# A change to a kernel

A Trainium2 kernel in raw Bass. Each change is traced through the code before it is run; then its result is given, and at the end why.

## The inputs

From the reference program:

~~~python
D_MODEL = 1024
BATCH = 1
SEQ = 1024
DEPTH = 1
DEC_BATCH = 8
DEC_SEQ = 8
PAST_LEN = 8192
PAGE_SIZE = 128
N_Q_HEADS = 8
N_KV_HEADS = 2
HEAD_DIM = 64
GQA_GROUP = N_Q_HEADS // N_KV_HEADS
ATT_WIDTH = N_Q_HEADS * HEAD_DIM
KV_WIDTH = N_KV_HEADS * HEAD_DIM
WINDOW = 128
ROPE_THETA = 500000.0
ROT_DIM = HEAD_DIM // 4
POOL_WINDOWS = (2, 4, 8, 16)
POOL_GROUPS = 4
POOL_WIDTH = D_MODEL - ATT_WIDTH
POOL_GROUP_DIM = POOL_WIDTH // POOL_GROUPS
POOL_STATE = 15
MIX_WIDTH = ATT_WIDTH + POOL_WIDTH
IN_WIDTH = ATT_WIDTH + 2 * KV_WIDTH + POOL_WIDTH
N_EXPERTS = 64
TOP_K = 8
N_EXPERT_GROUPS = 8
TOPK_GROUPS = 4
D_EXPERT = 256
D_SHARED = 256
ROUTED_SCALE = 2.5
EXPERT_BLOCK = 128
PLE_DIM = 256
EPS = 1e-6
kernel_name = 'hymba_swa_sink_pool_moe_ple_step'
_drawn_inputs = setup_inputs
def setup_inputs(seed: int = 0) -> dict:
    key = jax.random.key(seed)
    ks = jax.random.split(key, 32)
    def nrm(k, shape, scale):
        return jax.random.normal(k, shape, jnp.float32) * scale
    win = min(WINDOW, PAST_LEN)
    L = DEPTH
    return {
        'x_prompt': nrm(ks[0], (BATCH, SEQ, D_MODEL), 1.0),
        'x_sample': nrm(ks[1], (DEC_BATCH, DEC_SEQ, D_MODEL), 1.0),
        'cache_k': nrm(ks[2], (L, DEC_BATCH, win, N_KV_HEADS, HEAD_DIM), 1.0),
        'cache_v': nrm(ks[3], (L, DEC_BATCH, win, N_KV_HEADS, HEAD_DIM), 1.0),
        'state_pool': nrm(ks[4], (L, DEC_BATCH, POOL_STATE, POOL_WIDTH), 1.0),
        'p_prompt': nrm(ks[5], (L, BATCH, SEQ, PLE_DIM), 1.0),
        'p_sample': nrm(ks[6], (L, DEC_BATCH, DEC_SEQ, PLE_DIM), 1.0),
        'g_mix': 1.0 + nrm(ks[7], (L, D_MODEL), 0.02),
        'w_in': nrm(ks[8], (L, D_MODEL, IN_WIDTH), D_MODEL ** -0.5),
        'attn_sinks': nrm(ks[9], (L, N_Q_HEADS), 1.0),
        'w_pool': nrm(ks[10], (L, POOL_GROUPS, POOL_GROUP_DIM, POOL_GROUP_DIM), POOL_GROUP_DIM ** -0.5),
        'pool_scale': 1.0 + nrm(ks[11], (L, POOL_WIDTH), 0.1),
        'g_att_out': 1.0 + nrm(ks[12], (L, ATT_WIDTH), 0.02),
        'g_pool_out': 1.0 + nrm(ks[13], (L, POOL_WIDTH), 0.02),
        'w_out': nrm(ks[14], (L, MIX_WIDTH, D_MODEL), MIX_WIDTH ** -0.5),
        'g_ffn': 1.0 + nrm(ks[15], (L, D_MODEL), 0.02),
        'w_router': nrm(ks[16], (L, D_MODEL, N_EXPERTS), D_MODEL ** -0.5),
        'router_bias': nrm(ks[17], (L, N_EXPERTS), 0.01),
        'w_exp_gate': nrm(ks[18], (L, N_EXPERTS, D_MODEL, D_EXPERT), D_MODEL ** -0.5),
        'w_exp_up': nrm(ks[19], (L, N_EXPERTS, D_MODEL, D_EXPERT), D_MODEL ** -0.5),
        'w_exp_down': nrm(ks[20], (L, N_EXPERTS, D_EXPERT, D_MODEL), D_EXPERT ** -0.5),
        'w_sh_gate': nrm(ks[21], (L, D_MODEL, D_SHARED), D_MODEL ** -0.5),
        'w_sh_up': nrm(ks[22], (L, D_MODEL, D_SHARED), D_MODEL ** -0.5),
        'w_sh_down': nrm(ks[23], (L, D_SHARED, D_MODEL), D_SHARED ** -0.5),
        'g_ple': 1.0 + nrm(ks[24], (L, D_MODEL), 0.02),
        'w_ple_gate': nrm(ks[25], (L, D_MODEL, D_MODEL), D_MODEL ** -0.5),
        'w_ple_proj': nrm(ks[26], (L, PLE_DIM, D_MODEL), PLE_DIM ** -0.5),
        'g_final': 1.0 + nrm(ks[27], (D_MODEL,), 0.02),
    }
def setup_inputs(seed=0):
    import zlib
    import numpy as np
    out = dict(_drawn_inputs(seed))
    spreads = {}
    factors = {'g_ple': 154.406, 'g_final': 30.096}
    for name, (base, spread) in spreads.items():
        noise = np.random.default_rng([zlib.crc32(name.encode()), seed]).standard_normal(out[name].shape)
        drawn = base * np.exp(spread * noise) if base else spread * noise
        out[name] = jnp.asarray(drawn.astype(out[name].dtype))
    for name, factor in factors.items():
        out[name] = (out[name] * factor).astype(out[name].dtype)
    return out
~~~

## The kernel

This version passes the check below. Parts that the changes do not touch are left out, as marked.

~~~python
from contextlib import ExitStack
import numpy as np
import concourse.bass as bass
from concourse import mybir
F32 = mybir.dt.float32
F32R = mybir.dt.float32r
BF16 = mybir.dt.bfloat16
I32 = mybir.dt.int32
U32 = mybir.dt.uint32
ALU = mybir.AluOpType
ACT = mybir.ActivationFunctionType
AX = mybir.AxisListType
P = 128
D = 1024
SEQ = 1024
PROMPT_TILES = SEQ // P
SEQS = 8
STEPS = 8
NS = SEQS * STEPS
TILES = PROMPT_TILES + 1
SAMPLE = PROMPT_TILES
LAST_PROMPT = PROMPT_TILES - 1
PAST = 8192
HEADS, KV_HEADS, HD = 8, 2, 64
GROUP = HEADS // KV_HEADS
# ... lines 26 to 28 left out
IN_W = ATT + 2 * KV + POOL
# ... lines 30 to 36 left out
KC = D // P
E = 64
EG = 8
TOP = 8
TOP_GROUPS = 4
FE = 256
FC = FE // P
ROUTED_SCALE = 2.5
PLE = 256
# ... lines 46 to 48 left out
CAP = 212
ROUNDS = -(-(SEQ + NS) // CAP)
BLK = (P, CAP - P)
OVER_ROW = E * CAP
SPARE_ROW = OVER_ROW + (SEQ + NS) * TOP
# ... lines 54 to 60 left out
class Chain:
    def __init__(self, eng, sem):
        self.eng, self.sem, self.n = eng, sem, 0
    def did(self, ins):
        ins.then_inc(self.sem, 1)
        self.n += 1
    def wait(self):
        self.eng.wait_ge(self.sem, self.n)
    def clear(self):
        self.wait()
        self.eng.sem_clear(self.sem)
        self.n = 0
def rstd(own, pool, dst, src, width, half, ready):
    own.did(pool.tensor_scalar(dst, src, 1.0 / width, EPS, ALU.mult, ALU.add))
    own.wait()
    pool.tensor_tensor(dst, dst, half, ALU.pow).then_inc(ready, 1)
def build(nc, a, o, c):
# ... lines 78 to 80 left out
    with ExitStack() as ctx:
        def sb(name, shape, dt=F32):
            return ctx.enter_context(nc.sbuf_tensor(name, shape, dt))
        keep = dict(
            resid=sb("resid", [P, TILES, D]),
            ident=sb("ident", [P, P]),
            w_big=sb("w_big", [P, KC * IN_W]),
            raw_g=sb("raw_g", [P, KC, FE]), raw_u=sb("raw_u", [P, KC, FE]), raw_d=sb("raw_d", [P, FC, D]),
            place=sb("place", [P, E + 3, TILES]),
            **{n: ctx.enter_context(nc.semaphore(n)) for n in ("g_ld", "u_ld", "d_ld", "router_ld", "output_ld", "passed")},
        )
        mixer(nc, a, o, c, keep, o_dram)
        keep |= dict(
            w8=sb("w8", [P, TILES, TOP]),
            slots=sb("slots", [P, TILES * TOP], I32),
# ... lines 96 to 101 stand in the diff
                for part in ("hi", "lo"):
                    name = f"{part}_{m}"
                    keep[name] = split.enter_context(nc.sbuf_tensor(name, keep[f"raw_{m}"].shape, F32R))
                    keep[f"{part}_set_{m}"] = ctx.enter_context(nc.semaphore(f"{part}_set_{m}"))
# ... lines 106 to 108 left out
def router_weights(a, c, keep):
# ... lines 110 to 116 left out
    at, views = 0, {}
    for name, n, src, split in parts:
# ... lines 119 to 123 left out
def split_hi(act, keep, name, m, part):
    raw, hi = keep[f"raw_{name}"], keep[f"hi_{name}"]
    n = raw.shape[1] // HI_PARTS[name]
    w = slice(part * n, (part + 1) * n)
    act.activation(hi[:, w, :], raw[:, w, :], ACT.Copy).then_inc(keep[f"hi_set_{name}"], 1)
def split_lo(dve, keep, name, m):
    raw, hi, lo = keep[f"raw_{name}"], keep[f"hi_{name}"], keep[f"lo_{name}"]
    dve.wait_ge(keep[f"hi_set_{name}"], HI_PARTS[name] * (m + 1))
    dve.tensor_tensor(lo[:], raw[:], hi[:].bitcast(F32), ALU.subtract).then_inc(keep[f"lo_set_{name}"], 1)
def mixer(nc, a, o, c, keep, o_dram):
    resid, ident = keep["resid"], keep["ident"]
    with ExitStack() as ctx:
        def sb(name, shape, dt=F32):
            return ctx.enter_context(nc.sbuf_tensor(name, shape, dt))
        def sem(name):
            return ctx.enter_context(nc.semaphore(name))
# ... lines 140 to 184 left out
        X = [ctx.enter_context(nc.psum_tensor(f"X{i}", [P, 512], F32)) for i in range(2)]
# ... lines 186 to 190 left out
        ident_set, zeroed, sumsq, xs_ready, x_tr, x_ev, z_done, zq_ev, zk_ev = (sem(n) for n in (
# ... lines 192 to 197 left out
        proj_done, added = ([sem(f"{n}{half}") for half in range(2)] for n in ("proj_done", "added"))
# ... lines 199 to 205 left out
        def _(sp):
# ... lines 207 to 260 left out
            for b in range(SEQS):
                for g in range(KV_HEADS):
                    dst = mix[b * STEPS:(b + 1) * STEPS, g * GROUP * HD:(g + 1) * GROUP * HD]
# ... lines 264 to 454 left out
        def _(act):
            def square_sum(t, n, src):
                after(act, xs_ready, t)
                after(act, mix_sq, 2 * t - 2)
                act.activation(junk[0:n, :], src, ACT.Square, accum_out=st[0:n, 0:1]).then_inc(sumsq, 1)
# ... lines 460 to 537 left out
        def _(dve):
# ... lines 539 to 565 left out
            def q_copy(t, n):
                dve.wait_ge(qk_tr, t + 1)
                dst, src = qT[:].rearrange("p j q -> p (j q)")[:, 0:GROUP * n], X[0][:, 0:GROUP * n]
                if n != P:
                    dst = dst.rearrange("p (b j s) -> p j b s", j=GROUP, s=STEPS)
                    src = src.rearrange("p (j b s) -> p j b s", j=GROUP, s=STEPS)
# ... lines 572 to 682 left out
            dve.wait_ge(zeroed, 4)
# ... lines 684 to 686 left out
def router(nc, a, c, keep, rows_dram, y_dram):
    resid, ident, place, w8, slots, rounds, y_row = (
        keep[n] for n in ("resid", "ident", "place", "w8", "slots", "rounds", "y_row"))
    LAST = TILES - 1
    with ExitStack() as ctx:
        def sb(name, shape, dt=F32):
            return ctx.enter_context(nc.sbuf_tensor(name, shape, dt))
        def sem(name):
            return ctx.enter_context(nc.semaphore(name))
        w_r, s_gate, s_up, s_down, g_ffn, bias, tri_f, iota_e, valid = (
            router_weights(a, c, keep)[n][0] for n in (
                "w_r", "s_gate", "s_up", "s_down", "g_ffn", "bias", "tri_f", "iota_e", "valid"))
        tri = sb("tri", [P, P], BF16)
        ones = sb("ones", [P, P], BF16)
        row = sb("row2", [P, D])
        colT = sb("colT2", [P, KC, P])
# ... lines 703 to 708 stand in the diff
        score = sb("score", [P, E])
        biased = sb("biased", [P, E])
        top2 = sb("top2", [P, EG, 8])
# ... lines 712 to 719 left out
        idx8 = sb("idx8", [P, TILES, TOP])
        pos8 = sb("pos8", [P, TILES, TOP])
        hot = sb("hot", [P, TOP, E])
        prod = sb("prod", [P, TOP, E])
        maskf = sb("maskf", [P, E])
        maskb = sb("maskb", [P, E], BF16)
        sofar = sb("sofar", [P, E], BF16)
        pe_pos = sb("pe_pos", [P, E])
        sel8 = sb("sel8", [P, TOP])
# ... lines 729 to 734 stand in the diff
        X = [ctx.enter_context(nc.psum_tensor(f"RX{i}", [P, 512], F32)) for i in range(2)]
        R, G, U, C = (ctx.enter_context(nc.psum_tensor(n, [P, 512], F32)) for n in ("RR", "RG", "RU", "RC"))
        Y = [ctx.enter_context(nc.psum_tensor(f"RY{i}", [P, 512], F32)) for i in range(2)]
        sumsq, row_ready, row_st, x_tr, x_ev, r_done, g_done, u_done, e_ready, s_ready, h_ready, y_done = (
            sem(n) for n in ("sumsq2", "row_ready", "row_st", "x_tr2", "x_ev2", "r_done", "g_done", "u_done",
                             "e_ready", "s_ready", "h_ready2", "y_done2"))
# ... lines 741 to 752 stand in the diff
                sp.dma_start(rows_dram[bass.ds(at, P)], row[:]).then_inc(row_st, 16)
            sp.wait_ge(row_st, 16 * TILES)
            sp.wait_ge(rounds_known, 1)
            n_rounds = sp.value_load(rounds[0:1, 0:1], min_val=1, max_val=ROUNDS)
            with sp.If(n_rounds > 1):
                whole = (Y_ROWS - OVER_ROW) // P
                with sp.Fori(0, whole) as i:
                    at = sp.snap(i * P + OVER_ROW)
                    sp.dma_start(y_dram[bass.ds(at, P)], zero[:]).then_inc(cleared, 16)
# ... lines 762 to 765 left out
        def _(pool):
# ... lines 767 to 771 left out
            pool.memset(half[:], -0.5).then_inc(consts, 1)
            pool.wait_ge(consts, 1)
            norm(0)
            pool.memset(ones[:], 1.0).then_inc(consts, 1)
            pool.memset(sofar[:], 0.0).then_inc(consts, 1)
            pool.memset(place[:, E:E + 3, :], 0.0).then_inc(consts, 1)
            pool.memset(zero[:], 0.0).then_inc(consts, 1)
# ... lines 779 to 784 stand in the diff
                pe.wait_ge(row_ready, t + 1)
                after(pe, x_ev, 2 * t)
                for b in range(2):
                    for k in range(4):
                        ins = pe.transpose(X[b][:, k * P:(k + 1) * P], row[:, (4 * b + k) * P:(4 * b + k + 1) * P],
                                           ident[:])
                    ins.then_inc(x_tr, 1)
            def tile(t, following):
                pe.wait_ge(x_ev, 2 * t + 2)
# ... lines 794 to 808 left out
                pe.matmul(C[:, 0:E], ones[:], sofar[:], start=False, stop=True).then_inc(count_done, 1)
# ... lines 810 to 818 left out
            pe.wait_ge(consts, 5)
            tile(0, lambda: transposes(1))
            with pe.Fori(1, LAST) as t:
                tile(t, lambda: transposes(t + 1))
# ... lines 823 to 830 stand in the diff
                after(act, row_ready, t)
                act.activation(junk[:], resid[:, t, :], ACT.Square, accum_out=st[:, 0:1]).then_inc(sumsq, 1)
            def col_copy(t):
                for b in range(2):
                    act.wait_ge(x_tr, 2 * t + b + 1)
                    act.activation(colT[:, 4 * b:4 * b + 4, :], X[b][:].rearrange("p (k q) -> p k q", k=4),
                                   ACT.Copy).then_inc(x_ev, 1)
            def tile(t, following):
# ... lines 839 to 841 left out
                act.activation(sg[:, 0, :], G[:, 0:FC * P], ACT.Sigmoid).then_inc(e_ready, 1)
                following()
            def following(t, two):
                act.wait_ge(u_done, t + 1)
                col_copy(t + 1)
# ... lines 847 to 857 stand in the diff
                tile(t, lambda: following(t, True))
            tile(LAST - 1, lambda: following(LAST - 1, False))
            tile(LAST, lambda: None)
        @block.vector
        def _(dve):
            own = Chain(dve, dve_own)
            def norm(t):
# ... lines 865 to 867 left out
                dve.scalar_tensor_tensor(out=row[:].rearrange("p (k q) -> p q k", k=KC),
                                         in0=resid[:, t, :].rearrange("p (q k) -> p q k", k=KC), scalar=st[:, 2:3],
                                         in1=g_ffn.rearrange("p (q k) -> p q k", k=KC),
                                         op0=ALU.mult, op1=ALU.mult).then_inc(row_ready, 1)
# ... lines 872 to 932 left out
            def places(t):
                dve.wait_ge(count_done, t + 1)
# ... lines 935 to 942 left out
            def shared(t):
# ... lines 944 to 947 left out
                dve.tensor_tensor(hid[:].rearrange("p f q -> p (f q)"), sg[:, 1, :], U[:, 0:FC * P],
                                  ALU.mult).then_inc(h_ready, 1)
            def tile(t, then):
# ... lines 951 to 954 left out
                for half in range(2):
                    dve.wait_ge(y_done, 2 * t + half + 1)
                    w = slice(half * 512, (half + 1) * 512)
                    dve.tensor_tensor(resid[:, t, w], Y[half][:], resid[:, t, w], ALU.add).then_inc(y_added, 1)
                then()
                own.clear()
            dve.wait_ge(keep["router_ld"], 16 * 9)
            norm(0)
            for name in "gu":
                split_lo(dve, keep, name, 0)
            dve.wait_ge(consts, 5)
# ... lines 966 to 1028 stand in the diff
                        idx8[:, t, :].rearrange("p (k e) -> p k e", e=1).broadcast_to([P, TOP, E]), ALU.is_equal))
                    own.wait()
                    hot_sum(shift[:], sel8[:])
                    own.did(dve.tensor_scalar(v8[:], pos8[:, t, :], CAP + 0.5, None, ALU.is_gt))
                    own.wait()
                    own.did(dve.tensor_tensor(sel8[:], sel8[:], v8[:], ALU.mult))
                    own.wait()
                    own.did(dve.tensor_tensor(row_of[:, t * TOP:(t + 1) * TOP], row_of[:, t * TOP:(t + 1) * TOP],
                                              sel8[:], ALU.add))
# ... lines 1038 to 1044 stand in the diff
def experts(nc, a, c, keep, rows_dram, y_dram):
    ident, place, rounds, y_row = (keep[n] for n in ("ident", "place", "rounds", "y_row"))
    raw = dict(g=keep["raw_g"], u=keep["raw_u"], d=keep["raw_d"])
    ld = dict(g=keep["g_ld"], u=keep["u_ld"], d=keep["d_ld"])
    with ExitStack() as ctx:
        def sb(name, shape, dt=F32):
            return ctx.enter_context(nc.sbuf_tensor(name, shape, dt))
        def sem(name):
            return ctx.enter_context(nc.semaphore(name))
        hi = {m: keep[f"hi_{m}"] for m in "gud"}
        lo = {m: keep[f"lo_{m}"] for m in "gud"}
        x_hi = sb("x_hi", [P, KC, CAP], F32R)
        x_lo = sb("x_lo", [P, KC, CAP], F32R)
        h_hi = sb("h_hi", [P, FC, CAP], F32R)
        h_lo = sb("h_lo", [P, FC, CAP], F32R)
        rows = sb("rows", [P, 2, D])
# ... lines 1061 to 1072 stand in the diff
        GU = [ctx.enter_context(nc.psum_tensor(f"GU{i}", [P, 512], F32)) for i in range(2)]
        T = [ctx.enter_context(nc.psum_tensor(f"T{i}", [P, 512], F32)) for i in range(4)]
# ... lines 1075 to 1085 stand in the diff
        NH = E + 3
        block = ctx.enter_context(nc.Block())
        def each_round(eng, body):
            n = eng.value_load(rounds[0:1, 0:1], min_val=1, max_val=ROUNDS)
# ... lines 1090 to 1092 left out
        def _(sp):
            def load(e, m):
                for name, w in (("g", "w_exp_gate"), ("u", "w_exp_up"), ("d", "w_exp_down")):
                    src = a[w][0][bass.ds(e, 1)]
                    src = (src.rearrange("e (f p) d -> p (e f) d", p=P) if name == "d" else
# ... lines 1098 to 1115 stand in the diff
            pool.memset(warm[:], 0.0).then_inc(pool_on, 1)
            def one_round(r):
                with pool.Fori(0, NL) as k:
                    pool_after(pool, keep["passed"], idx_ready, r * NL + k + 2)
                    pool_after(pool, keep["passed"], x_tr, 4 * (r * NJ + k) + 1)
                    for b in range(2):
# ... lines 1122 to 1124 left out
                        ).then_inc(rows_ld, 16)
# ... lines 1126 to 1128 left out
        def _(pe):
# ... lines 1130 to 1133 left out
            def make_list(j, h, rows_read):
                pe.wait_ge(hot_ready, h + 1)
                pe.wait_ge(idx_ready, j + 1)
                pe.wait_ge(x_lo_ev, rows_read)
# ... lines 1138 to 1141 left out
                ins.then_inc(l_done, 1)
            def transposes(j, gathered):
                pe.wait_ge(rows_ld, 32 * gathered)
                for i in range(4):
                    bank = T[i]
                    if i == 0:
                        pe.wait_ge(x_lo_ev, 4 * j + 1)
# ... lines 1149 to 1153 left out
                    ins.then_inc(x_tr, 1)
# ... lines 1155 to 1174 left out
            def down_block(m, b, counts):
                for half in range(2):
                    q = 2 * b + half
                    rows_b = slice(b * P, b * P + BLK[b])
                    cols = slice(half * 512, (half + 1) * 512)
                    pe.wait_ge(y_ev, 4 * m + q + 1)
                    for f in range(FC):
                        if q == 0:
                            pe.wait_ge(h_ready, 2 * m + f + 1)
# ... lines 1184 to 1190 stand in the diff
                transposes(r * NJ, r * NL + 1)
                make_list(r * NL + 1, r * NH + 1, 4 * r * NJ + 5)
                with pe.Fori(0, E) as n:
                    pe.wait_ge(x_lo_ev, 4 * (r * NJ + n) + 5)
                    gate_up(r * E + n)
                    make_list(r * NL + n + 2, r * NH + n + 2, 4 * (r * NJ + n) + 5)
                    transposes(r * NJ + n + 1, r * NL + n + 2)
# ... lines 1198 to 1200 left out
        def _(act):
            def x_parts(j):
                for i in range(4):
                    act.wait_ge(x_tr, 4 * j + i + 2)
                    act.activation(x_hi[:, 2 * i:2 * i + 2, :], T[i][:, 0:2 * CAP].rearrange(
                        "p (k q) -> p k q", k=2), ACT.Copy).then_inc(x_hi_ev, 1)
# ... lines 1207 to 1214 stand in the diff
                act.activation(y[0:BLK[b], b, half * 512:(half + 1) * 512], Y[half][0:BLK[b], :],
                               ACT.Copy).then_inc(y_ev, 1)
            def store(first, m, b):
                at = act.snap(first + b * P)
                act.wait_ge(y_ev, 4 * m + 2 * b + 4)
                act.dma_start(y_dram[bass.ds(at, BLK[b])], y[0:BLK[b], b, :]).then_inc(y_st, 16)
            def one_round(r):
                x_parts(r * NJ)
                with act.Fori(0, E) as n:
                    m = r * E + n
                    j = r * NJ + n + 1
                    first = act.value_load(y_row[0:1, bass.ds(m, 1)], min_val=0, max_val=SPARE_ROW)
                    act.activation(warm[:], warm[:], ACT.Sigmoid).then_inc(warmed, 1)
                    act.wait_ge(ld["g"], 16 * m + 32)
                    act.wait_ge(g_used, m + 1)
                    split_hi(act, keep, "g", m + 1, 0)
                    for f in range(FC):
                        act.wait_ge(gu_done, 2 * m + f + 1)
                        act.activation(sig[:, f, :], GU[f][:, 0:CAP], ACT.Sigmoid).then_inc(sig_ready, 1)
                    x_parts(j)
                    act.wait_ge(ld["u"], 16 * m + 32)
                    split_hi(act, keep, "u", m + 1, 0)
                    act.wait_ge(y_st, 32 * m + 16)
# ... lines 1238 to 1244 left out
                    act.wait_ge(ld["d"], 16 * m + 32)
# ... lines 1246 to 1250 left out
        def _(dve):
            own = Chain(dve, dve_own)
            def one_hot(j, e):
                dve.wait_ge(l_done, j + 1)
                dve.tensor_tensor(hot[:, :, 0:CAP],
# ... lines 1256 to 1260 left out
                                  ALU.is_equal).then_inc(hot_ready, 1)
            def to_index(j):
                dve.wait_ge(l_done, j + 2)
                own.did(dve.tensor_reduce(idx_f[:], L.rearrange("p (b a) -> p b a", a=2), AX.X, ALU.add))
                own.wait()
                dve.tensor_copy(idx[:], idx_f[:]).then_inc(idx_ready, 1)
            def x_parts(j):
                for i in range(4):
                    w = slice(2 * i, 2 * i + 2)
                    dve.wait_ge(x_hi_ev, 4 * j + i + 1)
                    dve.tensor_tensor(x_lo[:, w, :], T[i][:, 0:2 * CAP].rearrange("p (k q) -> p k q", k=2),
                                      x_hi[:, w, :].bitcast(F32), ALU.subtract).then_inc(x_lo_ev, 1)
            def hidden(m, f):
# ... lines 1274 to 1276 left out
                own.did(dve.tensor_tensor(h2[:, f, :], h1[:, f, :], GU[f][:, CAP:2 * CAP], ALU.mult))
                own.wait()
                own.did(dve.tensor_copy(h_hi[:, f, :], h2[:, f, :]))
                own.wait()
                dve.tensor_tensor(h_lo[:, f, :], h2[:, f, :], h_hi[:, f, :].bitcast(F32),
                                  ALU.subtract).then_inc(h_ready, 1)
            dve.sem_inc(l_done, 1)
# ... lines 1284 to 1295 stand in the diff
                one_hot(r * NL + 1, 1)
                x_parts(r * NJ)
                to_index(r * NL + 1)
                one_hot(r * NL + 2, 2)
                own.clear()
                with dve.Fori(0, E) as n:
                    m = r * E + n
                    following = dve.snap(n + 3)
# ... lines 1304 to 1312 left out
                dve.wait_ge(hot_ready, NH * r + NH)
                dve.wait_ge(rows_ld, 32 * NL * r + 32 * NL)
# ... lines 1315 to 1317 left out
def output_weights(keep):
    return (keep["w_big"][:, 0:KC * D].rearrange("p (k n) -> p k n", k=KC),
            keep["w_big"][:, KC * D:KC * D + PLE // P * D].rearrange("p (f n) -> p f n", f=PLE // P))
def output(nc, a, o, keep, y_dram):
    resid, ident, w8, slots = (keep[n] for n in ("resid", "ident", "w8", "slots"))
    LAST = TILES - 1
    with ExitStack() as ctx:
        def sb(name, shape, dt=F32):
            return ctx.enter_context(nc.sbuf_tensor(name, shape, dt))
# ... lines 1327 to 1333 stand in the diff
        idx = sb("idx_k", [P, TOP], I32)
        wk = sb("wk", [P, TOP])
        ple_t = sb("ple_t", [P, PLE])
        row = sb("row4", [P, D])
        colT = sb("colT4", [P, KC, P])
        pT = sb("pT", [P, PLE // P, P])
# ... lines 1340 to 1343 left out
        st = sb("st4", [P, 8])
        half = sb("half4", [P, 1])
        X = [ctx.enter_context(nc.psum_tensor(f"OX{i}", [P, 512], F32)) for i in range(2)]
# ... lines 1347 to 1354 stand in the diff
                             "out_ready", "out_st"))
        y_ld = [sem(f"y_ld{k}") for k in range(TOP)]
        dve_own = sem("dve_own_output")
        pool_own, rstd_ready, fin_ready = sem("pool_own_output"), sem("rstd_ready4"), sem("fin_ready")
# ... lines 1359 to 1369 stand in the diff
                sp.dma_start(o["y_prompt"][0][bass.ds(at, P)], out[:]).then_inc(out_st, 16)
            sp.wait_ge(out_ready, TILES)
            sp.dma_start(o["y_sample"].rearrange("b s d -> (b s) d"), out[0:NS, :]).then_inc(out_st, 16)
            sp.wait_ge(out_st, 16 * TILES)
        @block.gpsimd
        def _(pool):
            pool.memset(ple[NS:P, SAMPLE, :], 0.0).then_inc(zeroed, 1)
            pool.wait_ge(zeroed, 1)
            pool.memset(half[:], -0.5).then_inc(zeroed, 1)
            n_rounds = pool.value_load(keep["rounds"][0:1, 0:1], min_val=1, max_val=ROUNDS)
            def gathers(t):
                pool_after(pool, keep["passed"], added, TOP * t)
                pool.tensor_copy(idx[:], slots[:, bass.ds(t * TOP, TOP)]).then_inc(idx_ready, 1)
                pool.tensor_copy(wk[:], w8[:, t, :]).then_inc(wk_ready, 1)
                pool_after(pool, keep["passed"], idx_ready, t + 1)
                for several, table in ((n_rounds < 2, y_dram[0:OVER_ROW, :]), (n_rounds > 1, y_dram[:, :])):
                    with pool.If(several):
                        for k in range(TOP):
                            pool.indirect_dma_start(
                                out=yk[:, k, :], out_offset=None, in_=table,
# ... lines 1390 to 1396 stand in the diff
            own = Chain(pool, pool_own)
            pool.wait_ge(zeroed, 2)
            def norm_in(t):
                pool_after(pool, keep["passed"], sumsq, t + 1)
# ... lines 1401 to 1420 left out
        def _(pe):
# ... lines 1422 to 1427 left out
            def transposes(t):
                pe.wait_ge(row_ready, t + 1)
                after(pe, x_ev, 2 * t)
                for b in range(2):
# ... lines 1432 to 1434 left out
                    ins.then_inc(x_tr, 1)
            def tile(t, last=False):
                pe.wait_ge(x_ev, 2 * t + 2)
# ... lines 1438 to 1447 left out
                for half in range(2):
                    for f in range(PLE // P):
                        ins = pe.matmul(J[half][:], pT[:, f, :], w_proj[:, f, half * 512:(half + 1) * 512],
                                        start=(f == 0), stop=(f == PLE // P - 1))
                    ins.then_inc(j_done, 1)
                if not last:
                    ple_transposes(t + 1)
            ple_transposes(0)
            transposes(0)
            pe.wait_ge(keep["output_ld"], 16 * 2)
            tile(0)
            with pe.Fori(1, LAST) as t:
                tile(t)
            tile(LAST, last=True)
        @block.scalar
        def _(act):
            def square_sum(t):
                act.wait_ge(added, TOP * t + TOP)
                act.activation(junk[:], resid[:, t, :], ACT.Square, accum_out=st[:, 0:1]).then_inc(sumsq, 1)
            def p_copy(t):
                act.wait_ge(p_tr, t + 1)
                act.activation(pT[:].rearrange("p f q -> p (f q)"), XP[:, 0:PLE], ACT.Copy).then_inc(p_ev, 1)
            def col_copy(t):
                act.wait_ge(x_tr, 2 * t + 1)
                act.activation(colT[:, 0:4, :], X[0][:].rearrange("p (k q) -> p k q", k=4),
                               ACT.Copy).then_inc(x_ev, 1)
# ... lines 1474 to 1492 left out
        def _(dve):
            own = Chain(dve, dve_own)
            def gather_sum(t, ks):
                if ks[0] == 0:
                    dve.wait_ge(wk_ready, t + 1)
                for k in ks:
                    dve.wait_ge(y_ld[k], 16 * (t + 1))
                    if k:
                        dve.wait_ge(added, TOP * t + k)
                    dve.scalar_tensor_tensor(out=resid[:, t, :], in0=yk[:, k, :], scalar=wk[:, k:k + 1],
                                             in1=resid[:, t, :], op0=ALU.mult, op1=ALU.add).then_inc(added, 1)
            def norm(t):
                dve.wait_ge(rstd_ready, t + 1)
                dve.scalar_tensor_tensor(out=row[:].rearrange("p (k q) -> p q k", k=KC),
                                         in0=resid[:, t, :].rearrange("p (q k) -> p q k", k=KC), scalar=st[:, 1:2],
                                         in1=g_ple[:].rearrange("p (q k) -> p q k", k=KC),
                                         op0=ALU.mult, op1=ALU.mult).then_inc(row_ready, 1)
            def col_copy(t):
                dve.wait_ge(x_tr, 2 * t + 2)
                dve.tensor_copy(colT[:, 4:8, :], X[1][:].rearrange("p (k q) -> p k q", k=4)).then_inc(x_ev, 1)
            def inject(t):
                for half in range(2):
# ... lines 1515 to 1519 left out
                    dve.tensor_tensor(resid[:, t, w], resid[:, t, w], inj[:, w], ALU.add).then_inc(injected, 1)
            def finish(t):
                dve.wait_ge(fin_ready, t + 1)
                after(dve, out_st, 16 * t)
                dve.scalar_tensor_tensor(out=out[:], in0=resid[:, t, :], scalar=st[:, 5:6], in1=g_fin[:],
                                         op0=ALU.mult, op1=ALU.mult).then_inc(out_ready, 1)
            def following(t, between):
                gather_sum(t, range(0, TOP // 2))
                between()
# ... lines 1529 to 1535 stand in the diff
            with dve.Fori(1, LAST) as t:
                following(t + 1, lambda: finish(t - 1))
                inject(t)
                own.clear()
# ... lines 1540 to 1542 left out
def constants():
# ... lines 1544 to 1567 left out
    src, dst = np.arange(P)[:, None], np.arange(P)[None, :]
# ... lines 1569 to 1589 left out
    tok = np.zeros((P, TILES, 2))
# ... lines 1591 to 1620 left out
~~~

## The check

Each version is built for the chip and then run in the instruction-level simulator with its race detector on. The run must end, and the outputs must be finite and agree with the reference within bounds. A version can fail by a data race, a semaphore race, a deadlock, NaN or inf, wrong values, a read of memory that it has not written, or a refusal by the build. The simulator fills memory that was never written with NaN and refuses most reads of bytes that still belong to an earlier tile.

## Change 1, to the kernel above

~~~diff
--- before.py
+++ after.py
@@ -96,6 +96,8 @@
             rounds=sb("rounds", [1, 1], I32),
             y_row=sb("y_row", [1, ROUNDS * E], I32),
             fill=sb("fill", [1, ROUNDS * E], I32),
+            iota1=sb("iota1", [P, CAP], BF16), tok=sb("tok", [P, TILES, 2], BF16),
+            ple=sb("ple", [P, TILES, PLE]),
         )
         with ExitStack() as split:
             for m in "gud":
@@ -703,6 +705,8 @@
         junk = sb("junk2", [P, D], BF16)
         st = sb("st2", [P, 4])
         half = sb("half2", [P, 1])
+        iota1_f = sb("iota1_f", [P, CAP])
+        tok_f = sb("tok_f", [P, TILES, 2])
         zero = sb("zero", [P, D])
         sg = sb("sg", [P, 2, 2 * P])
         hid = sb("hid", [P, FC, P])
@@ -729,6 +733,7 @@
         sums = sb("sums", [P, 2])
         tmp = sb("tmp", [P, 2, TILES * TOP])
         top = sb("top", [1, 2])
+        limits = sb("limits", [1, 2, ROUNDS - 1])
         cnt = sb("cnt", [1, 6, E])
         one_f = sb("one_f", [1, P])
         shift = sb("shift", [P, E])
@@ -741,12 +746,15 @@
         y_added, mask_ready, placed, consts, count_done = (
             sem(n) for n in ("y_added", "mask_ready", "placed", "consts2", "count_done"))
         shift_ready, rounds_known, cleared = sem("shift_ready"), sem("rounds_known"), sem("cleared")
+        list_ld = sem("list_ld")
         dve_own, pool_own, rstd_ready = sem("dve_own_router"), sem("pool_own_router"), sem("rstd_ready2")
         block = ctx.enter_context(nc.Block())
         @block.sync
         def _(sp):
             sp.dma_start(keep["raw_d"][:], a["w_exp_down"][0, 0].rearrange("(f p) d -> p f d", p=P)).then_inc(
                 keep["d_ld"], 16)
+            sp.dma_start(iota1_f[:], c["iota1"]).then_inc(list_ld, 16)
+            sp.dma_start(tok_f[:], c["tok"]).then_inc(list_ld, 16)
             with sp.Fori(0, TILES) as t:
                 at = sp.snap(t * P)
                 sp.wait_ge(row_ready, t + 1)
@@ -779,6 +787,10 @@
             pool.wait_ge(consts, 5)
             with pool.Fori(1, TILES) as t:
                 norm(t)
+            pool.wait_ge(list_ld, 32)
+            own.did(pool.tensor_copy(keep["iota1"][:], iota1_f[:]))
+            own.did(pool.tensor_copy(keep["tok"][:], tok_f[:]))
+            own.wait()
         @block.tensor
         def _(pe):
             def transposes(t):
@@ -823,8 +835,11 @@
             tile(LAST, lambda: None)
             pe.wait_ge(placed, TILES)
             pe.matmul(C[0:1, 0:E], ones[:, 0:1], sofar[:], start=True, stop=True).then_inc(count_done, 1)
-            pe.wait_ge(shift_ready, 1)
-            pe.matmul(C[:, 0:E], one_f[:], cnt[:, 5, :], start=True, stop=True).then_inc(count_done, 1)
+            pe.wait_ge(rounds_known, 1)
+            n_rounds = pe.value_load(rounds[0:1, 0:1], min_val=1, max_val=ROUNDS)
+            with pe.If(n_rounds > 1):
+                pe.wait_ge(shift_ready, 1)
+                pe.matmul(C[:, 0:E], one_f[:], cnt[:, 5, :], start=True, stop=True).then_inc(count_done, 1)
         @block.scalar
         def _(act):
             def square_sum(t):
@@ -847,11 +862,12 @@
                 if two:
                     square_sum(t + 2)
             square_sum(0)
-            for name in "gu":
+            for name in "gud":
                 act.wait_ge(keep[f"{name}_ld"], 16)
                 for part in range(HI_PARTS[name]):
                     split_hi(act, keep, name, 0, part)
-            square_sum(1)
+                if name == "u":
+                    square_sum(1)
             col_copy(0)
             tile(0, lambda: following(0, True))
             with act.Fori(1, LAST - 1) as t:
@@ -966,63 +982,66 @@
             own.did(dve.tensor_copy(tri[:], tri_f))
             own.wait()
             norm(1)
+            split_lo(dve, keep, "d", 0)
             tile(0, lambda: norm(2))
             with dve.Fori(1, LAST - 1) as t:
                 tile(t, lambda: norm(t + 2))
             tile(LAST - 1, lambda: None)
             tile(LAST, lambda: None)
+            row_of = tmp[:, 0, :]
+            limit, passed_by = limits[:, 0, :], limits[:, 1, :]
+            own.did(dve.scalar_tensor_tensor(out=row_of, in0=idx8[:].rearrange("p t k -> p (t k)"), scalar=float(CAP),
+                                             in1=pos8[:].rearrange("p t k -> p (t k)"), op0=ALU.mult, op1=ALU.add))
+            own.did(dve.tensor_scalar(limit, iota_e[0:1, 1:ROUNDS], float(CAP), 0.5, ALU.mult, ALU.add))
+            own.did(dve.memset(keep["fill"][:, E:ROUNDS * E], CAP))
+            own.did(dve.tensor_scalar(y_row[:, 0:E], iota_e[0:1, :], float(CAP), None, ALU.mult))
+            own.wait()
+            own.did(dve.tensor_scalar(row_of, row_of, -1.0, None, ALU.add))
             count, more, upto, first, flag, base = (cnt[:, i, :] for i in range(6))
             dve.wait_ge(count_done, TILES + 1)
             own.did(dve.tensor_copy(count, C[0:1, 0:E]))
-            own.did(dve.memset(keep["fill"][:, E:ROUNDS * E], CAP))
-            own.did(dve.memset(one_f[:], 1.0))
             own.wait()
+            own.did(dve.tensor_reduce(top[:, 0:1], count, AX.X, ALU.max))
             own.did(dve.tensor_copy(keep["fill"][:, 0:E], count))
-            own.did(dve.tensor_reduce(top[:, 0:1], count, AX.X, ALU.max))
-            own.did(dve.tensor_scalar(more, count, CAP + 0.5, None, ALU.is_gt))
-            own.did(dve.memset(top[:, 1:2], 1.0))
             own.wait()
-            own.did(dve.tensor_scalar(tmp[0:1, 0, 0:1], top[:, 0:1], CAP + 0.5, None, ALU.is_gt))
-            for r in range(2, ROUNDS):
-                own.wait()
-                own.did(dve.tensor_tensor(top[:, 1:2], top[:, 1:2], tmp[0:1, 0, 0:1], ALU.add))
-                own.did(dve.tensor_scalar(flag, count, r * CAP + 0.5, None, ALU.is_gt))
-                own.wait()
-                own.did(dve.tensor_scalar(tmp[0:1, 0, 0:1], top[:, 0:1], r * CAP + 0.5, None, ALU.is_gt))
-                own.did(dve.tensor_tensor(more, more, flag, ALU.add))
+            own.did(dve.tensor_scalar(passed_by, limit, top[:, 0:1], None, ALU.is_lt))
             own.wait()
-            own.did(dve.tensor_tensor(top[:, 1:2], top[:, 1:2], tmp[0:1, 0, 0:1], ALU.add))
-            own.did(dve.tensor_tensor_scan(upto, one_f[:, 0:E], more, 0.0, ALU.mult, ALU.add))
+            own.did(dve.tensor_reduce(top[:, 1:2], passed_by, AX.X, ALU.add))
             own.wait()
-            dve.tensor_copy(rounds[:], top[:, 1:2]).then_inc(rounds_known, 1)
-            own.did(dve.tensor_tensor(first, upto, more, ALU.subtract))
-            own.wait()
-            own.did(dve.tensor_scalar(first, first, float(CAP), float(OVER_ROW - SPARE_ROW), ALU.mult, ALU.add))
-            own.did(dve.tensor_scalar(y_row[:, 0:E], iota_e[0:1, :], float(CAP), None, ALU.mult))
-            own.wait()
-            for r in range(1, ROUNDS):
-                own.did(dve.tensor_scalar(flag, more, r - 0.5, None, ALU.is_gt))
-                own.did(dve.tensor_scalar(base, first, float((r - 1) * CAP), None, ALU.add))
-                own.wait()
-                own.did(dve.tensor_tensor(base, base, flag, ALU.mult))
-                own.wait()
-                own.did(dve.tensor_scalar(y_row[:, r * E:(r + 1) * E], base, float(SPARE_ROW), None, ALU.add))
-                own.wait()
-            own.did(dve.scalar_tensor_tensor(out=base, in0=iota_e[0:1, :], scalar=-float(CAP), in1=first,
-                                             op0=ALU.mult, op1=ALU.add))
-            own.wait()
-            dve.tensor_scalar(base, base, float(SPARE_ROW - CAP), None, ALU.add).then_inc(shift_ready, 1)
-            dve.wait_ge(count_done, TILES + 2)
-            own.did(dve.tensor_copy(shift[:], C[:, 0:E]))
-            row_of = tmp[:, 0, :]
-            own.did(dve.scalar_tensor_tensor(out=row_of, in0=idx8[:].rearrange("p t k -> p (t k)"), scalar=float(CAP),
-                                             in1=pos8[:].rearrange("p t k -> p (t k)"), op0=ALU.mult, op1=ALU.add))
-            own.wait()
-            own.did(dve.tensor_scalar(row_of, row_of, -1.0, None, ALU.add))
+            dve.tensor_scalar(rounds[:], top[:, 1:2], 1.0, None, ALU.add).then_inc(rounds_known, 1)
             own.clear()
             dve.wait_ge(rounds_known, 1)
             n_rounds = dve.value_load(rounds[0:1, 0:1], min_val=1, max_val=ROUNDS)
             with dve.If(n_rounds > 1):
+                own.did(dve.tensor_scalar(more, count, CAP + 0.5, None, ALU.is_gt))
+                own.did(dve.memset(one_f[:], 1.0))
+                own.wait()
+                for r in range(2, ROUNDS):
+                    own.did(dve.tensor_scalar(flag, count, r * CAP + 0.5, None, ALU.is_gt))
+                    own.wait()
+                    own.did(dve.tensor_tensor(more, more, flag, ALU.add))
+                    own.wait()
+                own.did(dve.tensor_tensor_scan(upto, one_f[:, 0:E], more, 0.0, ALU.mult, ALU.add))
+                own.wait()
+                own.did(dve.tensor_tensor(first, upto, more, ALU.subtract))
+                own.wait()
+                own.did(dve.tensor_scalar(first, first, float(CAP), float(OVER_ROW - SPARE_ROW), ALU.mult, ALU.add))
+                own.wait()
+                for r in range(1, ROUNDS):
+                    own.did(dve.tensor_scalar(flag, more, r - 0.5, None, ALU.is_gt))
+                    own.did(dve.tensor_scalar(base, first, float((r - 1) * CAP), None, ALU.add))
+                    own.wait()
+                    own.did(dve.tensor_tensor(base, base, flag, ALU.mult))
+                    own.wait()
+                    own.did(dve.tensor_scalar(y_row[:, r * E:(r + 1) * E], base, float(SPARE_ROW), None, ALU.add))
+                    own.wait()
+                own.did(dve.scalar_tensor_tensor(out=base, in0=iota_e[0:1, :], scalar=-float(CAP), in1=first,
+                                                 op0=ALU.mult, op1=ALU.add))
+                own.wait()
+                dve.tensor_scalar(base, base, float(SPARE_ROW - CAP), None, ALU.add).then_inc(shift_ready, 1)
+                dve.wait_ge(count_done, TILES + 2)
+                own.did(dve.tensor_copy(shift[:], C[:, 0:E]))
+                own.wait()
                 for t in range(TILES):
                     own.did(dve.tensor_tensor(
                         hot[:], iota_e.rearrange("p (a e) -> p a e", a=1).broadcast_to([P, TOP, E]),
@@ -1038,7 +1057,7 @@
                 own.clear()
             own.did(dve.tensor_tensor(
                 tmp[:, 1, :].rearrange("p (t k) -> p t k", k=TOP), row_of.rearrange("p (t k) -> p t k", k=TOP),
-                valid.rearrange("p (t k) -> p t k", k=1).broadcast_to([P, TILES, TOP]), ALU.mult))
+                valid[:].rearrange("p (t k) -> p t k", k=1).broadcast_to([P, TILES, TOP]), ALU.mult))
             own.wait()
             own.did(dve.tensor_copy(slots[:], tmp[:, 1, :]))
             own.wait()
@@ -1061,12 +1080,9 @@
         y = sb("y", [P, 2, D])
         sig = sb("sig", [P, FC, CAP])
         h1 = sb("h1", [P, FC, CAP])
-        h2 = sb("h2", [P, FC, CAP])
+        h2 = sig
         hot = sb("hot_slots", [P, TILES, 2 * P], BF16)
-        iota1_f = sb("iota1_f", [P, CAP])
-        iota1 = sb("iota1", [P, CAP], BF16)
-        tok_f = sb("tok_f", [P, TILES, 2])
-        tok = sb("tok", [P, TILES, 2], BF16)
+        iota1, tok = keep["iota1"], keep["tok"]
         idx = sb("idx", [P, 2], I32)
         idx_f = sb("idx_f", [P, 2])
         warm = sb("warm", [1, 2])
@@ -1075,11 +1091,13 @@
         Y = [ctx.enter_context(nc.psum_tensor(f"Y{i}", [P, 512], F32)) for i in range(2)]
         L = T[3][:, 2 * CAP:2 * CAP + 4]
         lo_set = {m: keep[f"lo_set_{m}"] for m in "gud"}
-        consts, hot_ready, l_done, idx_ready, rows_ld, x_tr, x_hi_ev, x_lo_ev = (
-            sem(n) for n in ("consts3", "hot_ready", "l_done", "idx_ready", "rows_ld", "x_tr3", "x_hi_ev", "x_lo_ev"))
+        hot_ready, l_done, idx_ready, rows_ld, x_tr, x_hi_ev, x_lo_ev = (
+            sem(n) for n in ("hot_ready", "l_done", "idx_ready", "rows_ld", "x_tr3", "x_hi_ev", "x_lo_ev"))
         g_used, gu_done, sig_ready, h_ready, y_done, y_ev, y_st = (
             sem(n) for n in ("g_used", "gu_done", "sig_ready", "h_ready3", "y_done3", "y_ev", "y_st"))
-        act_passed, warmed = sem("act_passed"), sem("warmed")
+        act_passed, warmed, gate_ld, gate_passed = (sem(n) for n in ("act_passed", "warmed", "gate_ld", "gate_passed"))
+        gate_w = a["w_ple_gate"][0].rearrange("(p k) n -> p (k n)", k=KC)
+        GATE_PIECE = KC * D // E
         dve_own, pool_on = sem("dve_own_experts"), sem("pool_on")
         NJ = E + 1
         NL = E + 2
@@ -1098,18 +1116,26 @@
                            src.rearrange("e (p k) f -> p (e k) f", k=KC))
                     sp.wait_ge(lo_set[name], m + 1)
                     sp.dma_start(raw[name][:], src).then_inc(ld[name], 16)
-            sp.dma_start(iota1_f[:], c["iota1"]).then_inc(y_st, 16)
-            sp.dma_start(tok_f[:], c["tok"]).then_inc(consts, 16)
+            sp.dma_start(output_weights(keep)[1], a["w_ple_proj"][0].rearrange("(f p) d -> p f d", p=P)).then_inc(
+                y_st, 16)
+            ple = keep["ple"]
+            for dst, src in ((ple[:, 0:PROMPT_TILES, :], a["p_prompt"][0, 0].rearrange("(t p) d -> p t d", p=P)),
+                             (ple[0:NS, SAMPLE, :], a["p_sample"][0].rearrange("b s d -> (b s) d"))):
+                sp.dma_start(dst, src).then_inc(keep["output_ld"], 16)
+            sp.wait_ge(rows_ld, 32)
             def one_round(r):
                 with sp.Fori(0, E - 1) as n:
                     e = sp.snap(n + 1)
+                    at = sp.snap(n * GATE_PIECE)
                     load(e, r * E + n)
+                    sp.dma_start(keep["w_big"][:, bass.ds(at, GATE_PIECE)], gate_w[:, bass.ds(at, GATE_PIECE)]).then_inc(
+                        gate_ld, 16)
                 load(0, r * E + (E - 1))
+                last = slice((E - 1) * GATE_PIECE, E * GATE_PIECE)
+                sp.dma_start(keep["w_big"][:, last], gate_w[:, last]).then_inc(gate_ld, 16)
+                sp.wait_ge(gate_ld, 16 * E * r + 16 * E)
+                sp.sem_inc(gate_passed, 1)
             each_round(sp, one_round)
-            sp.dma_start(output_weights(keep)[0],
-                         a["w_ple_gate"][0].rearrange("(p k) n -> p k n", k=KC)).then_inc(keep["output_ld"], 16)
-            sp.dma_start(output_weights(keep)[1],
-                         a["w_ple_proj"][0].rearrange("(f p) d -> p f d", p=P)).then_inc(keep["output_ld"], 16)
         @block.gpsimd
         def _(pool):
             pool.memset(hot[:, :, CAP:2 * P], 0.0).then_inc(pool_on, 1)
@@ -1184,7 +1210,6 @@
                         ins = three(Y[half][0:BLK[b], :], (h_hi[:, f, rows_b], h_lo[:, f, rows_b]),
                                     (hi["d"][:, f, cols], lo["d"][:, f, cols]), f == 0, f == FC - 1)
                     ins.then_inc(y_done, counts if half else 1)
-            pe.wait_ge(consts, 16)
             pe.wait_ge(pool_on, 1)
             def one_round(r):
                 make_list(r * NL, r * NH, 4 * r * NJ + 1)
@@ -1207,8 +1232,6 @@
             act.sem_inc(x_tr, 1)
             act.sem_inc(y_ev, 1)
             act.wait_ge(pool_on, 2)
-            act.wait_ge(ld["d"], 16)
-            split_hi(act, keep, "d", 0, 0)
             def copy_out(m, q):
                 b, half = divmod(q, 2)
                 act.wait_ge(y_done, 4 * m + q + 1)
@@ -1284,12 +1307,6 @@
             dve.sem_inc(idx_ready, 1)
             dve.sem_inc(x_lo_ev, 1)
             dve.sem_inc(y_ev, 1)
-            dve.wait_ge(consts, 16)
-            dve.wait_ge(y_st, 16)
-            own.did(dve.tensor_copy(iota1[:], iota1_f[:]))
-            own.did(dve.tensor_copy(tok[:], tok_f[:]))
-            own.clear()
-            split_lo(dve, keep, "d", 0)
             def one_round(r):
                 one_hot(r * NL, 0)
                 to_index(r * NL)
@@ -1327,7 +1344,7 @@
         def sem(name):
             return ctx.enter_context(nc.semaphore(name))
         w_gate, w_proj = output_weights(keep)
-        ple = sb("ple", [P, TILES, PLE])
+        ple = keep["ple"]
         g_ple = sb("g_ple", [P, D])
         g_fin = sb("g_fin", [P, D])
         yk = sb("yk", [P, TOP, D])
@@ -1347,8 +1364,8 @@
         XP = ctx.enter_context(nc.psum_tensor("OXP", [P, 512], F32))
         J = [ctx.enter_context(nc.psum_tensor(f"OJ{i}", [P, 512], F32)) for i in range(2)]
         G = [ctx.enter_context(nc.psum_tensor(f"OG{i}", [P, 512], F32)) for i in range(2)]
-        w_ld, zeroed, idx_ready, wk_ready, added, sumsq, row_ready, x_tr, x_ev = (
-            sem(n) for n in ("w_ld4", "zeroed4", "idx_ready4", "wk_ready", "added4", "sumsq4", "row_ready4", "x_tr4",
+        g_ld, zeroed, idx_ready, wk_ready, added, sumsq, row_ready, x_tr, x_ev = (
+            sem(n) for n in ("g_ld4", "zeroed4", "idx_ready4", "wk_ready", "added4", "sumsq4", "row_ready4", "x_tr4",
                              "x_ev4"))
         p_ready, p_tr, p_ev, j_done, g_done, g_ready, injected, fin_sq, out_ready, out_st = (
             sem(n) for n in ("p_ready4", "p_tr", "p_ev", "j_done", "g_done4", "g_ready", "injected", "fin_sq",
@@ -1359,11 +1376,8 @@
         block = ctx.enter_context(nc.Block())
         @block.sync
         def _(sp):
-            sp.dma_start(g_ple[:], a["g_ple"][0:1, :].broadcast_to([P, D])).then_inc(w_ld, 16)
-            sp.dma_start(ple[:, 0:PROMPT_TILES, :], a["p_prompt"][0, 0].rearrange("(t p) d -> p t d", p=P)).then_inc(
-                w_ld, 16)
-            sp.dma_start(ple[0:NS, SAMPLE, :], a["p_sample"][0].rearrange("b s d -> (b s) d")).then_inc(w_ld, 16)
-            sp.dma_start(g_fin[:], a["g_final"].rearrange("(a d) -> a d", a=1).broadcast_to([P, D])).then_inc(w_ld, 16)
+            sp.dma_start(g_ple[:], a["g_ple"][0:1, :].broadcast_to([P, D])).then_inc(g_ld, 16)
+            sp.dma_start(g_fin[:], a["g_final"].rearrange("(a d) -> a d", a=1).broadcast_to([P, D])).then_inc(g_ld, 16)
             with sp.Fori(0, PROMPT_TILES) as t:
                 at = sp.snap(t * P)
                 sp.wait_ge(out_ready, t + 1)
@@ -1390,7 +1404,7 @@
                                 in_offset=bass.IndirectOffsetOnAxis(ap=idx[:, k:k + 1], axis=0)).then_inc(y_ld[k], 16)
             def ple_inputs(t):
                 if isinstance(t, int) and t == 0:
-                    pool.wait_ge(w_ld, 16 * 4)
+                    pool.wait_ge(keep["output_ld"], 16 * 2)
                 else:
                     pool_after(pool, keep["passed"], p_tr, t)
                 pool.tensor_copy(ple_t[:], ple[:, t, :]).then_inc(p_ready, 1)
@@ -1529,7 +1543,7 @@
                 gather_sum(t, range(TOP // 2, TOP))
                 norm(t)
                 col_copy(t)
-            following(0, lambda: dve.wait_ge(w_ld, 16 * 4))
+            following(0, lambda: dve.wait_ge(g_ld, 16 * 2))
             following(1, lambda: None)
             inject(0)
             own.clear()
~~~

### Trace

1. Hunks, in order.
- `keep` gains `iota1`, `tok` (bf16) and `ple` [P, 9, 256].
- The router gains `iota1_f`, `tok_f`, `limits` [1,2,5] (ROUNDS = ceil(1088/212) = 6) and semaphore `list_ld`. SP loads the two lists and Pool casts them after its norms.
- PE's shift matmul into `C` moves under `If(n_rounds > 1)`.
- Act and DVE split expert 0's `d` weights in the router.
- DVE's count arithmetic is rewritten, with the overflow part moved into its `If`.
- Experts drops `consts` and the local lists and sets `h2 = sig`. SP loads `w_proj`, `ple` and 64 gate pieces into `w_big`, with `gate_ld` and `gate_passed`.
- Output uses `keep["ple"]`, renames `w_ld` to `g_ld`, and waits `output_ld` 32 for `ple`.

2. Does SBUF hold it in experts? Bytes per partition: resid 36864, ident 512, w_big 40960, three raw 24576, place 2412, w8 and slots 576, rounds 4, y_row and fill 3072; running 108976. New iota1 424, tok 36, ple 9216: 118652. Six hi/lo tensors at 8192: 167804. Local: x_hi and x_lo 13568, h_hi and h_lo 3392, rows and y 16384, sig and h1 3392, hot 4608, idx, idx_f and warm 24: 41368. Total 209172. The Trainium skill gives about 208 KiB usable, 212992. That leaves 3820 bytes, more than a few 32-byte roundings of small tensors use. The printed lines list every one of these allocations. Router locals that are printed come to about 28 KB over 167804, with a few small ones left out. Output only swaps its own `ple` for the kept one.

3. Lists. SP issues two DMAs, each +16 on `list_ld`; Pool waits 32, the full sum, before reading. `own.did` twice, then `own.wait()`. `own` and the body of `norm` are left out. The casts come after the last norm on the same engine. Values up to 212 are exact in bf16. The readers are in the next block. The old experts code also wrote freshly reallocated bytes at once (`sp.dma_start(iota1_f[:]...)`, the `hot` memset) under that same block boundary, so completion before experts rests on the block's end plus Pool's own wait.

4. Can the early `d` split deadlock? SP's first instruction loads `raw_d` with `d_ld` 16. Act: square_sum(0), g, u, square_sum(1), then d after `d_ld` 16, then col_copy(0). DVE: norm(0), lo g, lo u, norm(1), `split_lo(d)`, tile(0). Norm(1) needs the square sum that Act issues before d. `split_lo` waits `hi_set_d` at HI_PARTS times 1, which Act supplies without needing tile 0. No cycle. The removed experts lines made the same increments, so the `m + 1` waits later keep their counts. `HI_PARTS["d"]` is left out; the new loop issues exactly that many parts.

5. Count arithmetic. `row_of` is now read from `idx8` and `pos8` before the `count_done` wait. Was that wait ordering a same-engine read after write? The Trainium skill says Vector program order is not enough. `tile` ends with `own.clear()`, which waits for the chain. The writers in `places` are partly left out, but `hot_sum` in the overflow code feeds `sel8` under a following `own.wait()`, so its results run on that chain. This closes on `own.clear()`, as far as printed.

6. Values. `limit` = iota 1..5 times 212 plus 0.5 = 212.5 … 1060.5, shape [1,5] against `limits[:, 0, :]`. `own.wait()` stands before `row_of - 1` and before `limit` is read. `count` is copied from `C`, waited, then reduced to `top[:,0:1]`, waited, compared with `is_lt`, waited, summed, waited, plus 1. A maximum of 150 gives 0+1 = 1; 300 gives 1+1 = 2, as the old additions did. `rounds` is int32, written with `rounds_known`. SP, PE and DVE each wait on it before `value_load`.

7. The branches. With one round, `y_row[:, E:]` stays unwritten. Act's `value_load(y_row[0:1, bass.ds(m, 1)])` has m = r*64+n, at most 63 then, all written from `iota_e`. `fill` is still filled whole. PE skips its branch exactly when DVE skips the `shift_ready` increment and the `TILES + 2` wait, since all read the same `rounds`. In the taken branch: `more`, `one_f`, waited; each `flag` is waited before and after use; scan, `first`, `base`, waited; then `shift_ready`, matmul, copy, `own.wait()`. The chain is cleared before the `If` and at its end, so the Python count is 0 on both paths. PE's overwrite of `C` follows DVE's `count` copy through `rounds_known`.

8. `h2 = sig`. Does Act overwrite `sig[:, f, :]` while DVE still reads `h2`? For m=0, DVE makes h1 (lines left out), h2 over sig, `h_hi`, then `h_lo`, whose completion increments `h_ready`. PE's `down_block` waits `h_ready` 2m+f+1, that is 1 and 2, in its first pass. Its call is in left-out lines of the trip. Gate_up(1) comes on the next PE trip, raises `gu_done` 3 and 4, and only then does Act write `sig` for m=1. At m=63 of a round the same chain runs. So the last reader, `h_lo`, is ahead of the write. Writing h2 in place after h1 needs h1 complete, which h2's own input demands also.

9. `y_st`. The `w_proj` DMA replaces iota's as the first 16. Act waits `32 * m + 16`: at m=0, 16, when no store has been issued; at m=1, 48 = 16 + two stores. Each wait needs every increment issued so far, so no partial sums from different DMAs can pass it. `w_proj` is therefore landed by m=0.

10. `sp.wait_ge(rows_ld, 32)`: the first gathers need `idx_ready` 2 and `x_tr` 1. These come from DVE, PE and Act with their priming increments and with `pool_on`, none from SP. The next gathers wait `x_tr` 5, after PE has consumed the first at 32. No hang, and 32 means both gathers landed.

11. `w_big`. Columns: IN_W = 1280, 8·1280 = 10240. Gate fills 0..8191, `w_proj` 8192..10239; disjoint and exact. GATE_PIECE = 8192/64 = 128: n=0 covers 0..127, n=62 covers 7936..8063, `last` 8064..8191. The `p (k n)` order equals the old `p k n` view. `gate_ld` reaches 1024 per round and SP waits 1024(r+1), so a second round rewrites only after the first landed. Nobody waits on `gate_passed`, which harms nothing. Are router views still needed here? The printed experts lines take only `iota1`, `tok` and `place`, all in `keep`.

12. Output. `output_ld` gets 2 × 16 from the `ple` loads; Pool and PE wait 32. PE's weights are covered instead by SP's `gate_ld` wait and Act's `y_st` wait in the previous block. The memset touches partitions 64..127 of tile 8, the DMA 0..63. `g_ld` receives 32 and DVE waits 32 before `norm(0)`. A left-out use of `w_ld` cannot be checked.

13. No printed line fails. The riskiest access is Act's new write of `sig` against DVE's `h2` read, closed by `pe.wait_ge(h_ready, 2 * m + f + 1)` ahead of the next gate_up. Next come the SBUF margin of 3820 bytes and the early `row_of` read. A pass is the forecast.

Verdict before the run: it passes the check (chance of passing: 82 in 100).

### Result

The version passed the check.

## Why change 1 passed

A near version was refused by the build:

~~~text
AssertionError: ran out of SBUF while allocating tensor h2 (dt.float32[128, 2, 212]); need 1696B, have 0B (base=229344, top=229344)
  line 1631, in kernel: build(nc, a, o, c)
  line 109, in build: experts(nc, a, c, keep, rows_dram, y_dram)
  line 1083, in experts: h2 = sb("h2", [P, FC, CAP])
  line 1070, in sb: return ctx.enter_context(nc.sbuf_tensor(name, shape, dt))
~~~

From that version to this one (the hunks that bear on the fault; 6 others are left out):

~~~diff
--- before.py
+++ after.py
@@ -98,5 +98,5 @@
             fill=sb("fill", [1, ROUNDS * E], I32),
             iota1=sb("iota1", [P, CAP], BF16), tok=sb("tok", [P, TILES, 2], BF16),
-            ple=sb("ple", [P, TILES, PLE]), g_ple=sb("g_ple", [P, D]), g_fin=sb("g_fin", [P, D]),
+            ple=sb("ple", [P, TILES, PLE]),
         )
         with ExitStack() as split:
@@ -1081,5 +1081,5 @@
         sig = sb("sig", [P, FC, CAP])
         h1 = sb("h1", [P, FC, CAP])
-        h2 = sb("h2", [P, FC, CAP])
+        h2 = sig
         hot = sb("hot_slots", [P, TILES, 2 * P], BF16)
         iota1, tok = keep["iota1"], keep["tok"]
@@ -1347,5 +1345,7 @@
             return ctx.enter_context(nc.semaphore(name))
         w_gate, w_proj = output_weights(keep)
-        ple, g_ple, g_fin = (keep[n] for n in ("ple", "g_ple", "g_fin"))
+        ple = keep["ple"]
+        g_ple = sb("g_ple", [P, D])
+        g_fin = sb("g_fin", [P, D])
         yk = sb("yk", [P, TOP, D])
         idx = sb("idx_k", [P, TOP], I32)
~~~

The place that ran out in the near version is SBUF in `experts`, since `keep` and the six split weights stay allocated beneath it. The rule comes from the message: an allocation must end at or below `top=229344`.

The near version kept `g_ple=sb("g_ple", [P, D]), g_fin=sb("g_fin", [P, D])` through `experts`, 2 × 4096 = 8192 bytes per partition. With `h2 = sb("h2", [P, FC, CAP])` of 2 × 212 × 4 = 1696 bytes, it stopped at base 229344 with 0 bytes free.

This version's `keep` entry ends at `ple=sb("ple", [P, TILES, PLE]),` and the two vectors are allocated in `output`. The base after `h1` is then 229344 − 8192 = 221152. `hot` takes 4608, and `idx`, `idx_f` and `warm` take 32 each if padded to 32 bytes, giving 225856 and 3488 free. By that sum a separate `h2` would also have fitted. The alias `h2 = sig` alone would not have been enough, because `hot` would have needed 4608 bytes with none free. Neither variant was run.

The alias adds a reuse hazard. `pe.wait_ge(h_ready, 2 * m + f + 1)` likely keeps it right, but the call order of `down_block` is left out. The Trainium skill's roughly 208 KiB agrees with the limit if the 16 KiB scratch lies below the base.

On a chip. No chip run of this version is shown, and a pass in the simulator leaves that open.

The trace in hindsight. Step 2 decided it, with the byte sum, and step 8 covers the alias. Step 2's "leaves 3820 bytes" is false as free space: padding and the message's base leave 3488. Step 13 repeats the false margin. Its claim "list every one of these allocations" is unproved: the near base exceeds 16384 plus the printed sizes by 228, of which padding explains 100. Step 11's "take only `iota1`, `tok` and `place`" is false: `experts` also takes `ident`, `rounds`, `y_row` and the raw and split weights, all in `keep`.

Steps 3, 5, 8 and 9 rested on left-out lines: the constants' values, `places`, the `down_block` call and the store calls. The pass settles fit, hang, race and value doubts for this simulator run. It does not show which `If` branch ran.

To carry over. When buffers move into a scope that stays allocated across later phases, add up the fullest later phase in bytes with padding against the allocator's real top. When one buffer is then aliased to another, also find the wait that orders its next writer after its last reader.
